# A change to a kernel

A Trainium2 kernel in raw Bass. Each change is traced through the code before it is run; then its result is given, and at the end why.

## The inputs

From the reference program:

~~~python
D_MODEL = 1024
BATCH = 1
SEQ = 1024
DEPTH = 1
RET_HEADS = 4
RET_QK_DIM = D_MODEL // RET_HEADS
RET_V_DIM = 2 * RET_QK_DIM
RET_QK_WIDTH = RET_HEADS * RET_QK_DIM
RET_V_WIDTH = RET_HEADS * RET_V_DIM
RET_CHUNK = 128
ROPE_BASE = 10000.0
LRU_WIDTH = D_MODEL
LRU_BLOCK = 256
LRU_BLOCKS = LRU_WIDTH // LRU_BLOCK
LRU_CONV = 4
LRU_C = 8.0
FFN_HIDDEN = ((8 * D_MODEL // 3 + 255) // 256) * 256
FFN_CONV = 3
NORM_EPS = 1e-6
GN_EPS = 1e-5
IN_SIZES = (RET_QK_WIDTH, RET_QK_WIDTH, RET_V_WIDTH, RET_V_WIDTH, LRU_WIDTH, LRU_WIDTH, D_MODEL, D_MODEL)
IN_WIDTH = sum(IN_SIZES)
SPLIT_POINTS = [int(v) for v in np.cumsum(IN_SIZES)[:-1]]
kernel_name = "hybrid_retention_rglru_convffn"
_drawn_inputs = setup_inputs
def setup_inputs(seed: int = 0) -> dict:
    key = jax.random.key(seed)
    ks = jax.random.split(key, 24)
    f = jnp.float32
    def nrm(k, shape, scale):
        return jax.random.normal(k, shape, f) * scale
    u = jax.random.uniform(ks[12], (DEPTH, LRU_WIDTH), f, 0.9, 0.999)
    a0 = u ** (1.0 / LRU_C)
    return {
        "x": nrm(ks[0], (BATCH, SEQ, D_MODEL), 1.0),
        "in_norm_g": 1.0 + nrm(ks[1], (DEPTH, D_MODEL), 0.02),
        "w_in": nrm(ks[2], (DEPTH, D_MODEL, IN_WIDTH), D_MODEL ** -0.5),
        "ret_gn_g": 1.0 + nrm(ks[3], (DEPTH, RET_V_WIDTH), 0.02),
        "w_ret_o": nrm(ks[4], (DEPTH, RET_V_WIDTH, D_MODEL), RET_V_WIDTH ** -0.5),
        "lru_conv_w": nrm(ks[5], (DEPTH, LRU_CONV, LRU_WIDTH), LRU_CONV ** -0.5),
        "lru_conv_b": nrm(ks[6], (DEPTH, LRU_WIDTH), 0.02),
        "lru_w_a": nrm(ks[7], (DEPTH, LRU_BLOCKS, LRU_BLOCK, LRU_BLOCK), LRU_BLOCK ** -0.5),
        "lru_b_a": nrm(ks[8], (DEPTH, LRU_BLOCKS, LRU_BLOCK), 0.02),
        "lru_w_i": nrm(ks[9], (DEPTH, LRU_BLOCKS, LRU_BLOCK, LRU_BLOCK), LRU_BLOCK ** -0.5),
        "lru_b_i": nrm(ks[10], (DEPTH, LRU_BLOCKS, LRU_BLOCK), 0.02),
        "lru_a_param": jnp.log(a0) - jnp.log1p(-a0),
        "w_rnn_o": nrm(ks[13], (DEPTH, LRU_WIDTH, D_MODEL), LRU_WIDTH ** -0.5),
        "w_out": nrm(ks[14], (DEPTH, D_MODEL, D_MODEL), D_MODEL ** -0.5),
        "ffn_norm_g": 1.0 + nrm(ks[15], (DEPTH, D_MODEL), 0.02),
        "w_up": nrm(ks[16], (DEPTH, D_MODEL, 2 * FFN_HIDDEN), D_MODEL ** -0.5),
        "ffn_conv_w": nrm(ks[17], (DEPTH, FFN_CONV, 2 * FFN_HIDDEN), FFN_CONV ** -0.5),
        "ffn_conv_b": nrm(ks[18], (DEPTH, 2 * FFN_HIDDEN), 0.02),
        "w_down": nrm(ks[19], (DEPTH, FFN_HIDDEN, D_MODEL), FFN_HIDDEN ** -0.5),
        "final_norm_g": 1.0 + nrm(ks[20], (D_MODEL,), 0.02),
    }
def setup_inputs(seed=0):
    import zlib
    import numpy as np
    out = dict(_drawn_inputs(seed))
    spreads = {}
    factors = {'in_norm_g': 3.117,
     'ret_gn_g': 8.0,
     'lru_b_a': 54.286,
     'lru_b_i': 40.632,
     'ffn_norm_g': 11.371,
     'ffn_conv_b': 11.302,
     'final_norm_g': 8.7,
     'lru_conv_b': 3.65}
    for name, (base, spread) in spreads.items():
        noise = np.random.default_rng([zlib.crc32(name.encode()), seed]).standard_normal(out[name].shape)
        drawn = base * np.exp(spread * noise) if base else spread * noise
        out[name] = __import__('jax').numpy.asarray(drawn.astype(out[name].dtype))
    for name, factor in factors.items():
        out[name] = (out[name] * factor).astype(out[name].dtype)
    return out
~~~

## The kernel

This version passes the check below. Parts that the changes do not touch are left out, as marked.

~~~python
import concourse.bass as bass
from concourse import mybir
F32 = mybir.dt.float32
F32R = mybir.dt.float32r
ALU = mybir.AluOpType
ACT = mybir.ActivationFunctionType
P = 128
D = 1024
S = 1024
KT = D // P
HALF = 512
HEADS = 4
# ... lines 13 to 16 left out
BC = 256
# ... lines 18 to 25 left out
D_W = ["b11", "t4", "t2", "t1", "t3", "b22", "b21"]
D_BANK = [0, 4, 0, 4, 0, 4, 0]
D_FIRST = [True, True, False, True, False, False, True]
D_LAST = [False, True, False, False, True, True, True]
D_ORDER = [4, 5, 6, 7, 0, 1, 2, 3]
# ... lines 31 to 37 stand in the diff
LRU_BLOCKS = 4
NORM_EPS = 1e-6
GN_EPS = 1e-5
HI, LO = 0, 1
# ... lines 42 to 52 left out
O_KT = D // P // 2
O_PIECES = 8
O_W = ["b11", "b21", "t2", "t1", "b22", "t3", "t4"]
# ... lines 56 to 91 left out
def build(nc, a):
    ds = bass.ds
    top = [nc.sbuf_base + (-nc.sbuf_base) % 64]
    def at(name, shape, dt, offset):
        n = 4
        for x in shape[1:]:
            n *= x
        assert offset + n <= nc.sbuf_top, (name, offset + n - nc.sbuf_top)
        return nc.alloc_sbuf_tensor_at(name, shape, dt, offset=offset), offset + n
# ... lines 101 to 114 left out
    WS = top[0]
    ws = fixed("ws", [P, 2, 2, BE], F32R)
    K1 = 1024
    A = top[0] + (-top[0]) % 1024
    B = A + 64 * 1024
    C = B + 64 * 1024
    x_in, e = at("x_in", [P, 4, D], F32, B)
    xn_in, _ = at("xn_in", [P, 4, D], F32, e)
    x_late, _ = at("x_late", [P, 4, D], F32, B + 48 * K1)
    xt1, _ = at("xt1", [P, KT, HALF], F32, B)
    c12f, _ = at("c12f", [P, 4, HALF], F32, C + 16 * K1 + 512)
    ones, e = at("ones", [P, P], F32, C)
    rsb, _ = at("rsb", [P, 4, P], F32, e)
    actv, _ = at("actv", [P, 2, 2, 2, 4, HALF], F32R, A)
# ... lines 129 to 133 left out
    gws, _ = at("gws", [P, 2, 4 * BC], F32R, e)
    stg, _ = at("stg", [P, 2, S], F32, e)
    wq, _ = at("wq", [P, 4, BC], F32, C + 16 * K1)
    stage, _ = at("stage", [P, 2, 4 + S], F32, A21)
# ... lines 138 to 140 left out
    yr, _ = at("yr", [P, 2, 2, KT, HALF], F32R, B)
    xc, e = at("xc", [P, 2, 2, S], F32, B)
    gel, e = at("gel", [P, 2, 2, S], F32, e)
    xcs, _ = at("xcs", [P, 2, 2, S], F32R, e)
# ... lines 145 to 147 left out
    yacc, _ = at("yacc", [P, KT, S], F32, A)
# ... lines 149 to 161 left out
    tr, _ = at("tr", [P, 4, 4, BC], F32, A21)
# ... lines 163 to 165 left out
    mq, _ = at("mq", [P, 5, O_KT, HALF], F32, A + 48 * K1)
    msg, e = at("msg", [P, 6, HALF], F32, C)
    mrb, e = at("mrb", [P, 6, HALF], F32, e)
    msx, _ = at("msx", [P, 4, HALF], F32, B + 24 * K1)
    x1, _ = at("x1", [P, KT, D], F32, B + 32 * K1)
    xn1, _ = at("xn1", [P, KT, D], F32, A + 16 * K1)
# ... lines 172 to 178 left out
    caf, e = at("caf", [P, 4, HALF], F32, B + 32 * K1)
    cbf, e = at("cbf", [P, 4, HALF], F32, e)
    xs, _ = at("xs", [P, 7, 2, 4, HALF], F32R, A)
    A11, A12, A22, S2, S1, S3, S4 = 0, 6, 4, 2, 5, 1, 3
    s3f, e = at("s3f", [P, 4, HALF], F32, A + 48 * K1)
    s1f, _ = at("s1f", [P, 4, HALF], F32, e)
    a22f, e = at("a22f", [P, 4, HALF], F32, R0)
    fst, _ = at("fst", [P, 2, 2, 4 + S], F32, e)
    t4x, _ = at("t4x", [P, 2, 4, P], F32R, e)
    a11f, e = at("a11f", [P, 4, HALF], F32, e + 8 * K1)
    a12f, e = at("a12f", [P, 4, HALF], F32, e + 512)
# ... lines 190 to 195 stand in the diff
    u1x = a12f[:, 3, :]
    tt = [None, None]
    tt[0], _ = at("tt0", [P, 2, 4, P], F32, e)
    wx, e = at("wx", [P, 7, 2, 4, P], F32R, WS)
    tt[1], _ = at("tt1", [P, 2, 4, P], F32, e)
    tq, _ = at("tq", [P, 4, BC], F32, A21 + 12 * K1)
    wsd = [at(f"wsd{u}", [P, 2, 3, HALF], F32R, A + (0, 86)[u] * K1)[0] for u in range(2)]
    hsd = [at(f"hsd{u}", [P, 2, 3, HALF], F32R, A + (100, 32)[u] * K1)[0] for u in range(2)]
    hq = [at(f"hq{q}", [P, KD, HALF], F32, o)[0] for q, o in enumerate((A + 64 * K1, WS, R0, R0 + 22 * K1))]
    xb = [at(f"xb{h}", [P, 4, D], F32, A + (12, 44)[h] * K1)[0] for h in range(2)]
    gbc, e = at("gbc", [P, D], F32, A + 28 * K1)
    sqr, _ = at("sqr", [P, 2, D], F32, WS + 22 * K1)
# ... lines 208 to 233 left out
    sem = {n: nc.alloc_semaphore(n) for n in names}
# ... lines 235 to 247 left out
 "whole": ("wa_lo", 1), "neg_in": ("rb_ps", 1), "a12_in": ("rb", 4), "a11_in": ("q_hi", 4), "s4_f": ("nsp_done", 16), "s3_f": ("nhi_done", 16), "out_t": ("sp_st", 2), "out_done": ("const_in", 32)}
# ... lines 249 to 265 left out
    def split_hi(act, pair, slot, n=BE):
        act.wait_ge(raw_in[slot], pair * 32 + 32)
        act.wait_ge(blk[slot], pair + 1)
        act.activation(ws[:, slot, HI, 0:n], raw[:, slot, 0:n], ACT.Copy).then_inc(w_hi[slot], 1)
# ... lines 270 to 280 left out
        pe.matmul(out, w(HI), x(HI), start=first, stop=False, skip_group_check=True)
        pe.matmul(out, w(HI), x(LO), start=False, stop=False, skip_group_check=True)
        return pe.matmul(out, w(LO), x(HI), start=False, stop=last, skip_group_check=True)
    def feature_jobs(pe, slot, src, bank0, before, done, around=None, late_first=False):
# ... lines 285 to 313 left out
    IN_PREP = {"b1": 1, "t4": 2, "t2": 3, "t13": 4, "b22": 5}
# ... lines 315 to 324 left out
    PREP = {(0, "b1"): 1, (1, "b1"): 2, (0, "t4"): 3, (0, "t2"): 4, (1, "t4"): 5, (0, "t13"): 6, (1, "t2"): 7,
            (0, "b22"): 8, (1, "t1"): 9, (1, "t3"): 10, (1, "b22"): 11}
    STEADY = {"b1": 1, "t4": 2, "t13": 3, "t2": 4, "b22": 4}
    def prepared(b, group):
# ... lines 329 to 335 stand in the diff
            return COPIES[b, which]
        return b * 4 + (which + 1)
    def produced(b, q, plain=False):
        if isinstance(b, int) and b < 2 and not plain:
            return ORDER01.index((b, q)) + 1
        return b * 7 + (q + 1)
    def out_at(i):
        return *divmod(i - R_CHUNKS, 2), slice(2 * (i % 2), 2 * (i % 2) + 2)
    def chunk_left(eng, i):
# ... lines 345 to 348 left out
        else:
            p, c, _ = out_at(i)
# ... lines 351 to 361 left out
    def raw_view(u):
        return raw[:, u, :].rearrange("p (k c) -> p k c", k=KT)
    def raw_half(u, cols):
        return raw_view(u)[:, :, cols].rearrange("p (h k) c -> p h k c", h=2)
    M0, M1 = slice(0, P), slice(P, 2 * P)
# ... lines 367 to 410 left out
    with block:
        @block.sync
        def _(sp_):
# ... lines 414 to 434 left out
            def load_in(b):
# ... lines 436 to 441 left out
                else:
                    sp_.wait_ge(sem["f_lo"], in_prepared(b - 2, "b22"))
# ... lines 444 to 467 left out
            def load_wq(j):
                k, cols = j // 2, j % 2 * BC
                sp_.wait_ge(sem["tq_out"], 16 * (W_TILES + j))
                for slot, r, h in ((0, 1, 1), (1, 0, 1), (2, 0, 0), (3, 1, 0)):
                    row, col = (r * O_KT + k) * P, h * HALF + cols
                    sp_.dma_start(wq[:, slot, :], w_o[row:row + P, col:col + BC]).then_inc(sem["tq_in"], 16)
            w_to = a["w_ret_o"][0]
            def reto_pieces(j):
                k, cols, v = j // 2, j % 2 * BC, j % 4
                if j == 0:
                    sp_.wait_ge(sem["rot_done"], 16)
                    sp_.wait_ge(sem["tq_out"], 16 * W_TILES)
# ... lines 480 to 500 left out
            for n in range(LRU_BLOCKS):
# ... lines 502 to 508 left out
                if WO_AT[n - 1] and n:
                    sp_.wait_ge(sem["tq_out"], 16 * (W_TILES + WO_AT[n - 1][-1] + 1))
# ... lines 511 to 524 left out
                for j in WO_AT[n][:2]:
                    sp_.wait_ge(sem["gw_sp"], n + 2)
                    load_wq(j)
            for slot in range(2):
                load_columns(sp_, LAST_PAIR, slot, w_in, LAST_COL + slot * BC)
            sp_.wait_ge(sem["gi_ps"], 4 * LRU_BLOCKS)
            w_ro = a["w_rnn_o"][0]
# ... lines 532 to 539 stand in the diff
            tokens = scr_v.rearrange("(c p) n -> p c n", p=P)
            def chunk_load(r):
                h, j = STEPS[r]
# ... lines 543 to 586 left out
            def reto_w(i):
# ... lines 588 to 593 left out
                if name[0] == "t":
                    src = scr_q[{"t3": 0, "t1": 1, "t2": 2, "t4": 3}[name], k.start * P:k.stop * P, :]
# ... lines 596 to 601 left out
                rows = scr_yg[(k_half * R_KT + k0) * P:(k_half * R_KT + k1) * P, token_half * HALF:(token_half + 1) * HALF]
                sp_.dma_start(yq[q][:, k0:k1, :], rows.rearrange("(k p) s -> p k s", p=P)).then_inc(late_sem(name), 16)
# ... lines 604 to 614 stand in the diff
                h, j = STEPS[r]
                chunk_load(r)
# ... lines 617 to 702 left out
            sp_.wait_ge(sem["f_lo"], prepared(0, "b22") + W_L)
            load_up(2, 0)
            sp_.wait_ge(sem["f_lo"], prepared(1, "b22") + W_L)
            load_up(3, 1)
            with sp_.Fori(2, GROUPS) as g:
                for u in range(2):
                    b = g * 2 + u
                    sp_.wait_ge(sem["f_lo"], prepared(b - 2, "b22") + W_L)
                    load_up(b, u)
            def down_w(i):
                p, c, k0, n = down_at(i)
                u, name = i % 2, D_W[p]
                if i < 2:
                    sp_.wait_ge(sem["f_lo"], prepared(BLOCKS - 2 + i, "b22") + W_L)
# ... lines 717 to 735 left out
            sp_.wait_ge(sem["f_pr"], produced(BLOCKS - 1, 2) + W_P)
            down_h(0, 0, 0, 0, 2, "h11a")
            down_h(0, 0, 0, 2, 4, "h11b")
            sp_.wait_ge(sem["f_pr"], produced(BLOCKS - 1, 4) + W_P)
            down_h(0, 0, 0, 4, 11, "h11c")
            down_w(2)
            sp_.wait_ge(sem["f_pr"], produced(BLOCKS - 1, 6) + W_P)
# ... lines 743 to 785 left out
        def _(pool):
# ... lines 787 to 806 left out
            def store_wq(j):
                k, cols = j // 2, j % 2 * BC
                pool.wait_ge(sem["tq_st"], 3 * (W_TILES + j) + 3)
                pool.dma_start(scr_o[:, k * P:(k + 1) * P, cols:cols + BC].rearrange("q p c -> p q c"), wq[:, :, :]
                               ).then_inc(sem["tq_out"], 16)
# ... lines 812 to 847 left out
            def state_lo(h, j):
                slot = j % 2
                pool.wait_ge(sem["s_hi"], h * 7 + j + 1)
                pool.tensor_tensor(state_s[:, slot, LO, :, :], state[:, :, :], state_s[:, slot, HI, :, :].bitcast(F32),
                                   ALU.subtract).then_inc(sem["s_sp"], 1)
            RNNO_LO_AT = {4: (0, 1), 5: (1, 2), 6: (2, 3), 7: (3, 4)}
            def rnno_w_lo(h, j):
# ... lines 855 to 860 left out
                last = pool.tensor_tensor(ws[:, s_, LO, cols], raw[:, s_, cols], ws[:, s_, HI, cols].bitcast(F32), ALU.subtract)
                if q1 == 4:
                    last.then_inc(w_split[s_], 1)
            store_wq(WO_AT[-1][2])
# ... lines 865 to 871 stand in the diff
                h, j = STEPS[r]
                lo_parts(r)
# ... lines 874 to 896 left out
        def _(pe):
# ... lines 898 to 926 left out
            def in_product(b, q, u):
# ... lines 928 to 930 left out
                if q == 0:
                    pe.wait_ge(sem["f_lo"], in_prepared(b, "b1"))
# ... lines 933 to 937 left out
                elif q == 2:
                    pe.wait_ge(sem["f_lo"], in_prepared(b, "t4"))
                    if not early:
                        pe.wait_ge(sem["f_c"], b * 4 - 5)
                elif q == 3:
                    if early and b == 0:
                        pe.wait_ge(sem["q_st"], 5)
                    pe.wait_ge(sem["f_lo"], in_prepared(b, "t2"))
                    pe.wait_ge(sem["f_u"], b * 4 + 1)
                elif q == 4:
                    if early and b == 0:
                        pe.wait_ge(sem["q_st"], 7)
                    pe.wait_ge(sem["f_lo"], in_prepared(b, "t13"))
# ... lines 951 to 954 left out
                else:
                    if early and b == 0:
                        pe.wait_ge(sem["q_st"], 8)
                    pe.wait_ge(sem["f_lo"], in_prepared(b, "b22"))
# ... lines 959 to 963 left out
                last.then_inc(sem["f_pr"], 1)
# ... lines 965 to 1016 left out
            def rnno_unit(unit):
# ... lines 1018 to 1023 left out
                if unit == 0:
                    pe.wait_ge(sem["ys_sp"], KT + 2)
# ... lines 1026 to 1111 left out
            def reto(i, tiles):
                p, c, _ = reto_at(i)
# ... lines 1114 to 1144 left out
            def out(i, tiles=(0, 1, 2, 3)):
                p, c, _ = out_at(i)
# ... lines 1147 to 1172 left out
            def product(q, u, around=None, w=None):
# ... lines 1174 to 1181 left out
                last.then_inc(sem["f_pr"], 1)
            def block_waits(b, q, u):
                if q == 0:
                    pe.wait_ge(sem["f_lo"], prepared(b, "b1") + W_L)
# ... lines 1186 to 1190 left out
                elif q == 2:
                    pe.wait_ge(sem["f_lo"], prepared(b, "t4") + W_L)
                    if not (isinstance(b, int) and b < 2):
                        pe.wait_ge(sem["f_c"], b * 4 - 5 + W_C)
                elif q == 3:
                    pe.wait_ge(sem["f_lo"], prepared(b, "t2") + W_L)
                    pe.wait_ge(sem["f_u"], copied(b, U_P1) + W_U)
                elif q == 4:
                    pe.wait_ge(sem["f_lo"], prepared(b, "t1" if isinstance(b, int) and b == 1 else "t13") + W_L)
                    if not (isinstance(b, int) and b < 2):
                        pe.wait_ge(sem["f_c"], b * 4 - 4 + W_C)
                elif q == 5:
                    if isinstance(b, int) and b == 1:
                        pe.wait_ge(sem["f_lo"], prepared(b, "t3") + W_L)
                    pe.wait_ge(sem["f_u"], copied(b, U_U1) + W_U)
                else:
                    pe.wait_ge(sem["f_lo"], prepared(b, "b22") + W_L)
                    pe.wait_ge(sem["f_u"], copied(b, U_P5) + W_U)
            def part(b, q, u, around=None, w=None):
                block_waits(b, q, u)
                product(q, u, around, w)
# ... lines 1212 to 1218 left out
            part(0, 1, 0, w=bx[:, 0, 1])
# ... lines 1220 to 1228 left out
            part(1, 1, 1, w=bx[:, 1, 1])
            def from_slot(n):
                return lambda k: pe.wait_ge(sem["xs_lo"], n + k // 2)
            pe.wait_ge(sem["a22_in"], 4)
            pe.wait_ge(*late_count("s3_f", 4))
# ... lines 1234 to 1241 stand in the diff
            part(1, 5, 1)
            part(1, 6, 1)
            with pe.Fori(1, GROUPS) as g:
                for u in range(2):
                    for q in range(7):
                        part(g * 2 + u, q, u)
# ... lines 1248 to 1275 left out
        def _(act):
# ... lines 1277 to 1291 left out
            def late_hi(k):
                act.wait_ge(sem["xt1_f"], k + 1)
                act.activation(ax(HI, k, 1), xt1[:, k, :], ACT.Copy).then_inc(sem["nhi_done"], 1)
# ... lines 1295 to 1297 left out
            act.activation(ws[:, 0, HI, 0:BE // 2], raw[:, 0, 0:BE // 2], ACT.Copy).then_inc(sem["wa_hi"], 1)
# ... lines 1299 to 1303 left out
            act.activation(ws[:, 0, HI, BE // 2:], raw[:, 0, BE // 2:], ACT.Copy).then_inc(w_hi[0], 1)
# ... lines 1305 to 1325 left out
            def prep_hi(b, u, group):
                if group == "b1":
                    src, dst = raw_half(u, M0), wx[:, E_B11:E_B21 + 1, HI, :, :]
                elif group == "t4":
                    src, dst = raw_view(u)[:, 4:8, M0], wx[:, E_T4, HI, :, :]
                elif group == "t13":
                    src, dst = tt[u][:, :, :, :], wx[:, E_T1:E_T3 + 1, HI, :, :]
                elif group == "t1":
                    src, dst = tt[u][:, 0, :, :], wx[:, E_T1, HI, :, :]
                elif group == "t3":
                    src, dst = tt[u][:, 1, :, :], wx[:, E_T3, HI, :, :]
                elif group == "t2b22":
                    src, dst = raw_half(u, M1), wx[:, E_T2:E_B22 + 1, HI, :, :]
                elif group == "t2":
                    src, dst = raw_view(u)[:, 0:4, M1], wx[:, E_T2, HI, :, :]
                else:
                    src, dst = raw_view(u)[:, 4:8, M1], wx[:, E_B22, HI, :, :]
                act.activation(dst, src, ACT.Copy).then_inc(sem["f_hi"], 1)
            def comb_hi(dst, src, step):
                act.wait_ge(sem["q_st"], step)
                act.activation(dst, src[:, :, :], ACT.Copy).then_inc(sem["q_hi"], 1)
# ... lines 1347 to 1359 left out
            act.wait_ge(sem["f_t4"], 1)
# ... lines 1361 to 1367 left out
            def in_copy(b, u, which):
                q = (0, 3, 4, 5)[which]
                act.wait_ge(sem["f_pr"], produced(b, q, True))
                if which < 2 and b:
                    act.wait_ge(sem["f_c"], b * 4 - (3 if which == 0 else 0))
                act.activation(ub[:, which, :], ps[:, 4 * u + BANKS[q], :], ACT.Copy).then_inc(sem["f_u"], 1)
            IN_FUNC = {"g": ACT.Silu, "m": ACT.Sigmoid, "gr": ACT.Gelu_apprx_tanh}
            def in_out(b):
# ... lines 1376 to 1381 left out
                if kind == "g":
                    for m in range(2):
                        act.wait_ge(sem["o_act"], ACTED[b] + m + 1)
                        c = PRM["gn_g"] + (IN_COL[b] - COL_G) // P + m
                        act.activation(ost[:, u, m, :], ost[:, u, m, :], ACT.Copy, scale=prm[:, c:c + 1]).then_inc(
# ... lines 1387 to 1393 left out
            for b in range(IN_BLOCKS):
                u, more = b % 2, b + 1 < IN_BLOCKS
                early = b == 0 or IN_KIND[b - 1] == "xr"
                if b:
                    act.wait_ge(sem["f_t2"], b + 1)
                    act.wait_ge(sem["f_pr"], produced(b - 1, 6, True))
# ... lines 1400 to 1402 left out
                if more:
                    pair, slot = in_pair(b + 1)
                    act.wait_ge(raw_in[slot], pair * 32 + 32)
                    act.wait_ge(sem["f_pr"], produced(b, 1, True))
# ... lines 1407 to 1409 left out
                    act.wait_ge(sem["f_t4"], b + 2)
                    act.wait_ge(sem["f_pr"], produced(b, 2, True))
# ... lines 1412 to 1421 left out
                if more:
                    act.wait_ge(sem["f_t13"], b + 2)
                    act.wait_ge(sem["f_pr"], produced(b, 5, True))
# ... lines 1425 to 1439 left out
            for n in range(LRU_BLOCKS):
                i, u = V_PAIRS[0] + n, n % 2
                if n == 0:
                    act.wait_ge(sem["f_pr"], produced(IN_BLOCKS - 1, 6, True))
# ... lines 1444 to 1451 left out
                act.activation(gws[:, HI, :], graw[:, :], ACT.Copy).then_inc(sem["gw_hi"], 1)
# ... lines 1453 to 1455 left out
                act.activation(xcs[:, HI, :, :], xc[:, u, :, :], ACT.Copy).then_inc(sem["x_hi"], 1)
# ... lines 1457 to 1482 left out
            def yr_hi(t):
                act.wait_ge(sem[f"ys_in{t % 2}"], 16 * (t // 2 + 1))
                alone(act)
                act.activation(yr[:, :, HI, t, :], stg[:, t % 2, :].rearrange("p (h c) -> p h c", h=2), ACT.Copy).then_inc(sem["ys_hi"], 1)
# ... lines 1487 to 1500 left out
            def qk_hi(r):
# ... lines 1502 to 1505 left out
                act.activation(qkvs[:, slot, HI, QK_COLS], qkv[:, slot, QK_COLS], ACT.Copy).then_inc(sem["qhi"], 1)
            def v_hi(r):
                slot = r % 2
                act.activation(qkvs[:, slot, HI, V_COLS], qkv[:, slot, V_COLS], ACT.Copy).then_inc(sem["vhi"], 1)
# ... lines 1510 to 1514 left out
            def normalise(r):
                slot = r % 2
                if r >= 2:
                    act.wait_ge(sem["ont_ps"], r - 1)
# ... lines 1519 to 1524 stand in the diff
            def reto_w_hi(i):
                u = i % 2
# ... lines 1527 to 1531 left out
                act.activation(wsr[u][:, HI, :, :], out_raw(i), ACT.Copy).then_inc(late_sem("rw_hi"), 1)
            R_LOADS = {0: "y11", 1: "y22", 6: "y12"}
            R_FROM = {2: (1, "s2"), 3: (0, "s1"), 4: (2, "s3"), 5: (1, "s4")}
            def reto_y_hi(i):
# ... lines 1536 to 1543 left out
                act.activation(ysr[u][:, HI, :, :], yq[q][:, k, :], ACT.Copy).then_inc(late_sem("ry_hi"), 1)
# ... lines 1545 to 1551 left out
            for r in range(32):
# ... lines 1553 to 1555 left out
                act.activation(ktm[:, slot, HI, :], ps[:, 1, 0:QK], ACT.Copy).then_inc(sem["km_hi"], 1)
                act.wait_ge(sem["sc_mk"], r + 1)
                act.activation(scs[:, slot, HI, :], sc[:, slot, :], ACT.Copy).then_inc(sem["sc_hi"], 1)
# ... lines 1559 to 1566 left out
                if j < 7:
                    act.wait_ge(sem["t_done"], h * 7 + j + 1)
                    act.activation(state_s[:, slot, HI, :, :], state[:, :, :], ACT.Copy).then_inc(sem["s_hi"], 1)
                if j == 3 and h < 3:
# ... lines 1571 to 1573 left out
                    act.activation(ws[:, s_, HI, 0:BE // 2], raw[:, s_, 0:BE // 2], ACT.Copy).then_inc(late_sem("w_hi_a"), 1)
                if j == 5 and h < 3:
                    pair, s_ = rnno_pair(h + 1)
                    act.activation(ws[:, s_, HI, BE // 2:], raw[:, s_, BE // 2:], ACT.Copy).then_inc(w_hi[s_], 1)
# ... lines 1578 to 1585 left out
            def reto_copy(p):
                half, n = ((1, 0), (0, 0), (1, 1), (0, 1))[p]
                act.wait_ge(*late_count("r_b", 4 * p + 4))
                for q in range(2):
                    act.activation(yacc[:, 4 * n + 2 * q:4 * n + 2 * q + 2, half * HALF:(half + 1) * HALF],
                                   ps[:, D_BANK[p] + 2 * q:D_BANK[p] + 2 * q + 2, :], ACT.Copy).then_inc(sem["r_cp"], 1)
            def out_y_hi(i):
# ... lines 1593 to 1596 left out
                act.activation(ysr[u][:, HI, :, :], mq[:, O_FORM[p], k, :], ACT.Copy).then_inc(late_sem("ry_hi"), 1)
# ... lines 1598 to 1602 left out
            def norm2(t):
                act.wait_ge(sem["x1_done"], x1_count(t))
                norm_scale_act(act, x1, t, sem["ss_done"], sem["std_done"], xn1, KT)
            for i in range(R_CHUNKS, R_CHUNKS + O_CHUNKS):
# ... lines 1607 to 1615 left out
                elif i == R_CHUNKS + 12:
                    norm2(2)
                    norm2(3)
# ... lines 1619 to 1622 left out
            def s_hi(slot, src, ready):
                for c in range(2):
                    ready(c)
                    act.activation(xs[:, slot, HI, 2 * c:2 * c + 2, :], src[:, 2 * c:2 * c + 2, :], ACT.Copy).then_inc(
                        sem["xs_hi"], 1)
            for k in range(4):
                turned(k + 1)
                act.activation(a11f[:, k, :], ps[:, k, :], ACT.Copy, scale=gcol[k]).then_inc(late_sem("a11_in"), 1)
            s_hi(A11, a11f, lambda c: act.wait_ge(*late_count("a11_in", 2 * c + 2)))
            norm2(4)
# ... lines 1633 to 1642 stand in the diff
            prep_hi(0, 0, "t2")
            act.wait_ge(sem["f_t4"], 2 + W_T)
# ... lines 1645 to 1650 stand in the diff
                act.wait_ge(sem["f_pr"], produced(b, q) + W_P)
                if isinstance(b, int) and b == 1:
                    if which == U_U1:
                        dst = u1x
                        act.wait_ge(sem["xs_lo"], 14)
                    else:
                        act.wait_ge(sem["f_c"], {U_P1: 1, U_P5: 2, U_U2: 3}[which] + W_C)
                elif which < 2 and not (isinstance(b, int) and b == 0):
                    act.wait_ge(sem["f_c"], b * 4 - (3 if which == 0 else 0) + W_C)
                act.activation(dst, ps[:, 4 * u + BANKS[q], :], ACT.Copy).then_inc(sem["f_u"], 1)
            act.wait_ge(sem["x1_st2"], 16)
            for k in range(4):
                turned(8 + k + 1)
# ... lines 1664 to 1676 stand in the diff
            prep_hi(1, 1, "t1")
            act.wait_ge(sem["xs_lo"], 12)
            s_hi(S4, a12f, lambda c: act.wait_ge(*late_count("s4_f", c + 1)))
            copy_u(0, 0, U_U2)
            prep_hi(1, 1, "t3")
            copy_u(1, 1, U_P5)
            copy_u(1, 1, U_U1)
            act.wait_ge(sem["f_pr"], produced(0, 6) + W_P)
            prep_hi(1, 1, "b22")
# ... lines 1686 to 1701 left out
            def next_b1_hi(b, u):
                act.wait_ge(fraw[1 - u], (b + 1 if u else b) * 16 + 32)
                act.wait_ge(sem["f_pr"], produced(b, 1) + W_P)
                prep_hi(b + 1, 1 - u, "b1")
            def next_t4_hi(b, u):
                act.wait_ge(sem["f_t4"], b + 2 + W_T)
                act.wait_ge(sem["f_pr"], produced(b, 2) + W_P)
                prep_hi(b + 1, 1 - u, "t4")
            def next_t13_hi(b, u):
                act.wait_ge(sem["f_t13"], b + 2 + W_T)
                act.wait_ge(sem["f_pr"], produced(b, 5) + W_P)
# ... lines 1713 to 1718 left out
            def steady(b, u, more=True):
                second = isinstance(b, int) and b == 2
                act.wait_ge(sem["f_t2"], b + 1 + W_T)
                act.wait_ge(sem["f_pr"], produced(b - 1, 6) + W_P)
# ... lines 1723 to 1749 left out
            def down_w_hi(i):
# ... lines 1751 to 1753 left out
                if i < 2:
                    act.wait_ge(sem["f_pr"], produced(BLOCKS - 1, 4 if i else 0) + W_P)
# ... lines 1756 to 1763 left out
            def down_h_hi(i):
# ... lines 1765 to 1773 left out
                if i < 2:
                    act.wait_ge(sem["f_pr"], produced(BLOCKS - 1, 3 if i else 1) + W_P)
                else:
                    act.wait_ge(sem["d_b"], i - 1)
                act.activation(hsd[u][:, HI, 0:n, :], hq[q][:, k0:k0 + n, :], ACT.Copy).then_inc(sem["dh_hi"], 1)
# ... lines 1779 to 1807 left out
        def _(dve):
# ... lines 1809 to 1876 left out
            def combine_t2(b, u, w_t=W_T):
                r = raw_view(u)
                dve.wait_ge(sem["f_t13"], b + 1 + w_t)
                dve.tensor_tensor(r[:, 0:4, M1], r[:, 4:8, M1], tt[u][:, 0, :, :], ALU.subtract).then_inc(sem["f_t2"], 1)
            def combine_t4(b, u, w_t=W_T, lo=None):
                r = raw_view(u)
                dve.wait_ge(sem["f_t2"], b + 1 + w_t)
                dve.wait_ge(sem["f_lo"], lo if lo else prepared(b, "b1") + W_L)
                dve.tensor_tensor(r[:, 4:8, M0], r[:, 4:8, M0], r[:, 0:4, M1], ALU.subtract).then_inc(sem["f_t4"], 1)
            def prep_lo(b, u, group, hi_count=None):
                first = isinstance(b, int) and b < 2 and hi_count is None
                dve.wait_ge(sem["f_hi"], hi_count if hi_count else prepared(b, "t2" if group == "t2b22" else group) + W_L)
                if group == "b1":
                    src, dst, hi = raw_half(u, M0), wx[:, E_B11:E_B21 + 1, LO, :, :], wx[:, E_B11:E_B21 + 1, HI, :, :]
                elif group == "t4" and first and b == 1:
                    src, dst, hi = raw_view(u)[:, 4:8, M0], t4x[:, LO, :, :], t4x[:, HI, :, :]
                elif group == "t4":
                    src, dst, hi = raw_view(u)[:, 4:8, M0], wx[:, E_T4, LO, :, :], wx[:, E_T4, HI, :, :]
                elif group == "t13":
                    src, dst, hi = tt[u][:, :, :, :], wx[:, E_T1:E_T3 + 1, LO, :, :], wx[:, E_T1:E_T3 + 1, HI, :, :]
                elif group == "t1":
                    src, dst, hi = tt[u][:, 0, :, :], wx[:, E_T1, LO, :, :], wx[:, E_T1, HI, :, :]
                elif group == "t3":
                    src, dst, hi = tt[u][:, 1, :, :], wx[:, E_T3, LO, :, :], wx[:, E_T3, HI, :, :]
                elif group == "t2b22":
                    src, dst, hi = raw_half(u, M1), wx[:, E_T2:E_B22 + 1, LO, :, :], wx[:, E_T2:E_B22 + 1, HI, :, :]
                elif group == "t2":
                    src, dst, hi = raw_view(u)[:, 0:4, M1], wx[:, E_T2, LO, :, :], wx[:, E_T2, HI, :, :]
                else:
                    src, dst, hi = raw_view(u)[:, 4:8, M1], wx[:, E_B22, LO, :, :], wx[:, E_B22, HI, :, :]
                dve.tensor_tensor(dst, src, hi.bitcast(F32), ALU.subtract).then_inc(sem["f_lo"], 1)
# ... lines 1908 to 1969 left out
            def in_c(b, u, n):
                pair, kind = in_pair(b)[0], IN_KIND[b]
                if n == 0:
# ... lines 1973 to 1977 left out
                    dve.wait_ge(sem["f_pr"], produced(b, 1, True))
# ... lines 1979 to 1985 left out
                else:
                    dve.wait_ge(sem["f_pr"], produced(b, 6, True))
# ... lines 1988 to 1990 left out
            def combine(w, n):
                dve.wait_ge(sem["tq_in"], 64 * (n + 1))
                dve.tensor_tensor(w[:, 0:2, :], w[:, 0:2, :], w[:, 1:3, :], ALU.subtract).then_inc(sem["tq_st"], 1)
                dve.wait_ge(sem["tq_st"], 3 * n + 1)
                dve.tensor_tensor(w[:, 2, :], w[:, 0, :], w[:, 2, :], ALU.add).then_inc(sem["tq_st"], 1)
                dve.wait_ge(sem["tq_st"], 3 * n + 2)
                dve.tensor_tensor(w[:, 3, :], w[:, 3, :], w[:, 2, :], ALU.subtract).then_inc(sem["tq_st"], 1)
# ... lines 1998 to 2052 left out
            for n in range(LRU_BLOCKS):
# ... lines 2054 to 2057 left out
                dve.tensor_tensor(gws[:, LO, :], graw[:, :], gws[:, HI, :].bitcast(F32), ALU.subtract).then_inc(
# ... lines 2059 to 2080 left out
            for slot in range(2):
                split_after(split_lo, dve, i, slot)
                for t in range(4 * slot, 4 * slot + 4):
# ... lines 2084 to 2091 stand in the diff
                half, m = RNNO_JOBS[job]
                cols = slice(half * HALF, (half + 1) * HALF)
# ... lines 2094 to 2121 left out
            def gate(r):
                slot = r % 2
                if r >= 2:
                    dve.wait_ge(*late_count(f"yst{slot}", 16 * (r // 2)))
                dve.wait_ge(sem["ont_ps"], r + 1)
# ... lines 2127 to 2132 stand in the diff
                                  ALU.subtract).then_inc(sem["f_lo"], 1)
            def reto_w_lo(i):
                u = i % 2
                dve.wait_ge(*late_count("rw_hi", i + 1))
                dve.tensor_tensor(wsr[u][:, LO, :, :], out_raw(i),
                                  wsr[u][:, HI, :, :].bitcast(F32), ALU.subtract).then_inc(late_sem("rw_lo"), 1)
            def reto_y_lo(i):
# ... lines 2140 to 2142 left out
                dve.tensor_tensor(ysr[u][:, LO, :, :], yq[q][:, k, :], ysr[u][:, HI, :, :].bitcast(F32),
# ... lines 2144 to 2264 left out
            def out_add(p, half, n, q):
                dve.wait_ge(sem["o_ps"], 4 * p + 2 * q + 2)
                dve.wait_ge(sem["x_re"], 80 if half else 16)
                t, bank, cols = 4 * half + 2 * q, O_BANK[p] + 2 * q, slice(n * HALF, (n + 1) * HALF)
                dve.tensor_tensor(x1[:, t:t + 2, cols], x1[:, t:t + 2, cols], ps[:, bank:bank + 2, :], ALU.add
                                  ).then_inc(sem["x1_done"], 1)
# ... lines 2271 to 2275 left out
            def norm2(t):
                norm_apply_dve(dve, x1, xn1, t, sem["std_done"], sem["rs_done"], sem["xn_done"], KT)
            def s_lo(slot, src, c, count):
                dve.wait_ge(sem["xs_hi"], count)
                k = slice(2 * c, 2 * c + 2)
                dve.tensor_tensor(xs[:, slot, LO, k, :], src[:, k, :], xs[:, slot, HI, k, :].bitcast(F32),
                                  ALU.subtract).then_inc(sem["xs_lo"], 1)
# ... lines 2283 to 2301 left out
            out_add(0, 0, 0, 0)
            out_lo(i + 4)
            out_add(0, 0, 0, 1)
# ... lines 2305 to 2308 left out
            out_add(1, 0, 0, 0)
            out_add(1, 0, 0, 1)
            out_lo(i + 7)
            out_s4(0)
# ... lines 2313 to 2320 stand in the diff
                late_sem("neg_in"), 1)
            combine_t13(0, 0)
            combine_t2(0, 0)
            out_lo(i + 10)
            out_add(4, 0, 1, 0)
            out_add(4, 0, 1, 1)
            out_lo(i + 11)
            first_b1_lo(0)
            norm2(0)
            norm2(1)
            out_lo(i + 12)
            out_add(5, 1, 1, 0)
            out_add(5, 1, 1, 1)
            norm2(2)
            norm2(3)
# ... lines 2336 to 2338 left out
            s_lo(A11, a11f, 0, 1)
            out_last(0)
            s_lo(A11, a11f, 1, 2)
            out_last(1)
            norm2(4)
# ... lines 2344 to 2346 left out
            norm2(5)
            combine_t2(1, 1)
            combine_t4(1, 1)
            s_lo(A12, a12f, 0, 3)
            s_lo(A12, a12f, 1, 4)
            for t in range(6, 8):
                norm2(t)
# ... lines 2354 to 2359 stand in the diff
                dve.scalar_tensor_tensor(out=s3f[:, k, :], in0=ps[:, (5, 2, 3, 6)[k], :], scalar=neg_g[:, k:k + 1],
                                         in1=a11f[:, k, :], op0=ALU.mult, op1=ALU.add).then_inc(late_sem("s3_f"), 1)
            def combine_s2(c):
# ... lines 2363 to 2365 left out
                dve.tensor_tensor(a22f[:, k, :], a22f[:, k, :], s3f[:, k, :], ALU.subtract).then_inc(sem["s2_f"], 1)
            for k in range(4):
                combine_s3(k)
            s_lo(A22, a22f, 0, 5)
            s_lo(A22, a22f, 1, 6)
            combine_s2(0)
            combine_s2(1)
            def combine_s1(c):
                k = slice(2 * c, 2 * c + 2)
                dve.wait_ge(sem["s2_f"], c + 1)
                dve.tensor_tensor(s1f[:, k, :], a11f[:, k, :], a22f[:, k, :], ALU.add).then_inc(sem["s1_f"], 1)
# ... lines 2377 to 2385 stand in the diff
            def add_c11(b, u):
                dve.wait_ge(sem["f_pr"], produced(b, 1) + W_P)
                dve.wait_ge(sem["f_u"], copied(b, U_P1) + W_U)
                dve.tensor_tensor(fst[:, u, 0, 4:4 + HALF], ps[:, 4 * u + 1, :], ub[:, U_P1, :], ALU.add).then_inc(sem["f_c"], 1)
            def add_c22_c21(b, u):
                dve.wait_ge(sem["f_u"], copied(b, U_U2) + W_U)
                dve.tensor_tensor(fst[:, u, 1, 4 + HALF:], ub[:, U_U2, :], ub[:, U_P5, :], ALU.add).then_inc(sem["f_c"], 1)
                dve.tensor_tensor(fst[:, u, 0, 4 + HALF:], ps[:, 4 * u + 3, :], ub[:, U_U2, :], ALU.add).then_inc(sem["f_c"], 1)
            def add_c12(b, u):
                dve.wait_ge(sem["f_pr"], produced(b, 6) + W_P)
                dve.tensor_tensor(fst[:, u, 1, 4:4 + HALF], ps[:, 4 * u + 2, :],
                                  u1x if isinstance(b, int) and b == 1 else ub[:, U_U1, :], ALU.add).then_inc(sem["f_c"], 1)
            def conv_tap(b, u, m, q):
                dst, src = (vt if u else gt)[:, m, :], fst[:, u, m, 4 - q:4 - q + S]
# ... lines 2400 to 2407 left out
            def multiply(g):
                dve.wait_ge(sem["g_silu"], g * 2 + 2)
                dve.wait_ge(sem["conv_done"], g * 4 + 4)
# ... lines 2411 to 2417 stand in the diff
                k = slice(2 * c, 2 * c + 2)
                dve.tensor_tensor(a12f[:, k, :], a12f[:, k, :], a22f[:, k, :], ALU.subtract).then_inc(late_sem("s4_f"), 1)
            prep_lo(0, 0, "b22")
            prep_lo(1, 1, "t1")
            s_lo(S4, a12f, 0, 13)
            s_lo(S4, a12f, 1, 14)
            add_c22_c21(0, 0)
            prep_lo(1, 1, "t3")
            add_c12(0, 0)
            prep_lo(1, 1, "b22")
            def body(b, u, more=True):
# ... lines 2429 to 2433 left out
                add_c11(b, u)
# ... lines 2435 to 2629 left out
~~~

## The check

Each version is built for the chip and then run in the instruction-level simulator with its race detector on. The run must end, and the outputs must be finite and agree with the reference within bounds. A version can fail by a data race, a semaphore race, a deadlock, NaN or inf, wrong values, a read of memory that it has not written, or a refusal by the build. The simulator fills memory that was never written with NaN and refuses most reads of bytes that still belong to an earlier tile.

## Change 1, to the kernel above

~~~diff
--- before.py
+++ after.py
@@ -31,7 +31,7 @@
 W_TILES = 2 * KD
 W_AT = [0, 2, 4, 5, 6, 7] + list(range(8, 24))
 WO_TILES = 8
-WO_AT = [[], [0, 1], [2, 3], [4, 5, 6, 7]]
+WO_AT = [[0], [1, 2], [3, 4], [5, 6, 7]]
 W_ALL = W_TILES + WO_TILES
 IN_BLOCKS = 28
 W_T, W_L, W_P, W_U, W_C = IN_BLOCKS, 4 * IN_BLOCKS + 1, 7 * IN_BLOCKS, 4 * IN_BLOCKS, 4 * IN_BLOCKS
@@ -190,6 +190,7 @@
     gt, _ = at("gt", [P, 2, S], F32, R0)
     vt, _ = at("vt", [P, 2, S], F32, R0 + 24 * K1 + 512)
     rwo, _ = at("rwo", [P, 2, 2, HALF], F32, e)
+    t2x, _ = at("t2x", [P, 2, 4, P], F32R, A + 16 * K1)
     bx, _ = at("bx", [P, 2, 2, 2, 4, P], F32R, A + 80 * K1)
     ub, e = at("ub", [P, 4, HALF], F32, e)
     U_P1, U_U1, U_P5, U_U2 = 0, 1, 2, 3
@@ -329,7 +330,7 @@
         if isinstance(b, int) and b < 2:
             return PREP[b, group]
         return b * 4 + (STEADY[group] + 3)
-    ORDER01 = [(0, 0), (1, 0), (0, 1), (1, 1), (0, 2), (1, 2), (0, 3), (0, 4), (1, 3), (0, 5), (1, 4), (0, 6), (1, 5), (1, 6)]
+    ORDER01 = [(0, 0), (1, 0), (0, 1), (1, 1), (0, 2), (1, 2), (0, 3), (1, 3), (0, 4), (0, 5), (1, 4), (0, 6), (1, 5), (1, 6)]
     COPIES = {(0, U_P1): 1, (0, U_U1): 2, (1, U_P1): 3, (0, U_P5): 4, (0, U_U2): 5, (1, U_P5): 6, (1, U_U1): 7, (1, U_U2): 8}
     def copied(b, which):
         if isinstance(b, int) and b < 2:
@@ -532,8 +533,8 @@
             for t in range(KT):
                 if t == 4:
                     load_columns(sp_, PAIR_RNNO, 0, w_ro, 0)
-                if t in (0, 5):
-                    load_wq(WO_AT[-1][2 + t // 5])
+                if t == 0:
+                    load_wq(WO_AT[-1][2])
                 sp_.wait_ge(sem["ys_sp"], t + 1)
                 sp_.wait_ge(sem[f"ysto{t // 2 % 2}"], 16 * (t // 4 + 1))
                 sp_.dma_start(stg[:, t % 2, :], scr_y[t * P:(t + 1) * P, :]).then_inc(sem[f"ys_in{t % 2}"], 16)
@@ -604,11 +605,11 @@
             def stored_y(n):
                 for slot in range(2):
                     sp_.wait_ge(*late_count(f"yst{slot}", 16 * n))
-            sp_.wait_ge(sem["ys_sp"], KT + 2)
             for slot in range(2):
                 sp_.wait_ge(stored[slot], 16 * LAST_PAIR)
             chunk_load(0)
             chunk_load(1)
+            sp_.wait_ge(sem["ys_sp"], KT + 2)
             sp_.dma_start(stg[:, :, :], sg_rows(0)).then_inc(sem["sg_in"], 16)
             gate_load(0)
             for r in range(2, 32):
@@ -865,7 +866,6 @@
             store(LAST_PAIR, 0, rows(LAST_COL))
             lo_parts(0)
             lo_parts(1)
-            store_wq(WO_AT[-1][3])
             store(LAST_PAIR, 1, rows(LAST_COL + BC))
             state_lo(0, 0)
             for r in range(2, 32):
@@ -1234,8 +1234,8 @@
             part(0, 2, 0, from_slot(5))
             part(1, 2, 1, w=t4x)
             part(0, 3, 0, from_slot(7))
+            part(1, 3, 1, w=t2x)
             part(0, 4, 0, from_slot(9))
-            part(1, 3, 1)
             part(0, 5, 0, from_slot(11))
             part(1, 4, 1)
             part(0, 6, 0, from_slot(13))
@@ -1519,6 +1519,9 @@
                 act.wait_ge(sem["h_nb"], r + 1)
                 act.activation(on[:, slot, :], ps[:, 2, :], ACT.Identity, scale=hn[:, slot, 11:12],
                                bias=hn[:, slot, 12:13]).then_inc(sem["on_done"], 1)
+            def first_t2_hi():
+                act.wait_ge(sem["f_t4"], 2 + W_T)
+                act.activation(t2x[:, HI, :, :], raw_view(1)[:, 0:4, M1], ACT.Copy).then_inc(sem["f_hi"], 1)
             def first_b1_hi(b):
                 act.wait_ge(fraw[b], 32)
                 act.activation(bx[:, b, :, HI, :, :], raw_half(b, M0), ACT.Copy).then_inc(sem["f_hi"], 1)
@@ -1633,10 +1636,9 @@
             for k in range(4):
                 turned(4 + k + 1)
                 act.activation(a12f[:, k, :], ps[:, k, :], ACT.Copy, scale=gcol[4 + k]).then_inc(late_sem("a12_in"), 1)
-            norm2(5)
             act.wait_ge(sem["x1_st"], 32)
             s_hi(A12, a12f, lambda c: act.wait_ge(*late_count("a12_in", 2 * c + 2)))
-            for t in range(6, 8):
+            for t in range(5, 8):
                 norm2(t)
             act.wait_ge(sem["f_t4"], 1 + W_T)
             prep_hi(0, 0, "t4")
@@ -1645,6 +1647,7 @@
             act.wait_ge(sem["x1_st3"], 16)
             act.wait_ge(sem["xn_done"], 12)
             act.activation(t4x[:, HI, :, :], raw_view(1)[:, 4:8, M0], ACT.Copy).then_inc(sem["f_hi"], 1)
+            prep_hi(0, 0, "t13")
             def copy_u(b, u, which):
                 q = (0, 3, 4, 5)[which]
                 dst = ub[:, which, :]
@@ -1664,13 +1667,13 @@
                 act.activation(a22f[:, k, :], ps[:, (2, 3, 6, 7)[k], :], ACT.Copy, scale=gcol[4 + k]).then_inc(sem["a22_in"], 1)
             s_hi(A22, a22f, lambda c: act.wait_ge(sem["a22_in"], 2 * c + 2))
             copy_u(0, 0, U_P1)
-            prep_hi(0, 0, "t13")
+            first_t2_hi()
             s_hi(S2, a22f, lambda c: act.wait_ge(sem["s2_f"], c + 1))
             act.wait_ge(sem["f_pr"], produced(1, 1) + W_P)
             s_hi(S1, s1f, lambda c: act.wait_ge(sem["s1_f"], c + 1))
+            act.wait_ge(sem["f_pr"], produced(1, 3) + W_P)
             s_hi(S3, s3f, lambda c: act.wait_ge(*late_count("s3_f", 2 * c + 2)))
             copy_u(0, 0, U_U1)
-            prep_hi(1, 1, "t2")
             copy_u(1, 1, U_P1)
             copy_u(0, 0, U_P5)
             prep_hi(0, 0, "b22")
@@ -2084,8 +2087,8 @@
                     dve.wait_ge(sem["ys_hi"], t + 1)
                     dve.tensor_tensor(yr[:, :, LO, t, :], stg[:, t % 2, :].rearrange("p (h c) -> p h c", h=2),
                                       yr[:, :, HI, t, :].bitcast(F32), ALU.subtract).then_inc(sem["ys_sp"], 1)
-                    if t in (1, 7):
-                        combine(wq, W_TILES + WO_AT[-1][2 + t // 7])
+                    if t == 1:
+                        combine(wq, W_TILES + WO_AT[-1][2])
             def rnno_gated(q):
                 n, job = q // 4, q % 4
                 pair, slot = rnno_pair(n)
@@ -2127,6 +2130,10 @@
                 dve.wait_ge(sem[f"gr{slot}"], 16 * (r // 2 + 1))
                 dve.tensor_tensor(ych[:, slot, :, :], ps[:, 5, :].rearrange("p (m c) -> p m c", m=4), gch[:, slot, :, :],
                                   ALU.mult).then_inc(sem["y_done"], 1)
+            def first_t2_lo():
+                dve.wait_ge(sem["f_hi"], prepared(1, "t2") + W_L)
+                dve.tensor_tensor(t2x[:, LO, :, :], raw_view(1)[:, 0:4, M1], t2x[:, HI, :, :].bitcast(F32),
+                                  ALU.subtract).then_inc(sem["f_lo"], 1)
             def first_b1_lo(b):
                 dve.wait_ge(sem["f_hi"], prepared(b, "b1") + W_L)
                 dve.tensor_tensor(bx[:, b, :, LO, :, :], raw_half(b, M0), bx[:, b, :, HI, :, :].bitcast(F32),
@@ -2313,8 +2320,8 @@
             out_add(2, 0, 1, 0)
             out_add(2, 0, 1, 1)
             out_lo(i + 8)
+            out_add(3, 1, 1, 0)
             out_s4(1)
-            out_add(3, 1, 1, 0)
             out_add(3, 1, 1, 1)
             out_lo(i + 9)
             dve.tensor_scalar(neg_g[:, :], prm[:, PRM["ffn_g"]:PRM["ffn_g"] + KT], -1.0, None, ALU.mult).then_inc(
@@ -2354,6 +2361,7 @@
             prep_lo(0, 0, "t4")
             prep_lo(0, 0, "t2")
             prep_lo(1, 1, "t4")
+            prep_lo(0, 0, "t13")
             dve.wait_ge(*late_count("neg_in", 1))
             def combine_s3(k):
                 dve.wait_ge(sem["tr_ps"], 20 + k + 1)
@@ -2377,9 +2385,9 @@
             s_lo(S2, a22f, 0, 7)
             combine_s1(0)
             s_lo(S2, a22f, 1, 8)
-            prep_lo(0, 0, "t13")
+            first_t2_lo()
+            combine_s1(1)
             s_lo(S1, s1f, 0, 9)
-            combine_s1(1)
             dve.wait_ge(sem["s1_f"], 2)
             dve.wait_ge(sem["f_pr"], produced(1, 2) + W_P)
             dve.memset(fst[:, :, :, 0:4], 0.0)
@@ -2411,7 +2419,6 @@
                 dve.tensor_tensor(vt[:, :, :], vt[:, :, :], gt[:, :, :], ALU.mult).then_inc(sem["a_mul"], 1)
             s_lo(S1, s1f, 1, 10)
             add_c11(0, 0)
-            prep_lo(1, 1, "t2")
             s_lo(S3, s3f, 0, 11)
             s_lo(S3, s3f, 1, 12)
             for c in range(2):
~~~

### Trace

1. The diff, in order.
- `WO_AT` redistributes the eight `wq` tiles over the four LRU blocks; `t2x` (4 KiB at A+16K) is new; `ORDER01` puts (1,3) before (0,4).
- SP: one `load_wq` in the `KT` loop instead of two; the `ys_sp` wait moves below two `chunk_load` calls.
- Pool: one `store_wq` goes.
- PE: `part(1, 3, 1, w=t2x)` moves before `part(0, 4, 0, ...)`.
- ACT: `first_t2_hi` is new; `norm2(5)` moves; `prep_hi(0, 0, "t13")` moves up; a wait on `produced(1, 3)` appears before `s_hi(S3)`; `prep_hi(1, 1, "t2")` goes.
- DVE: one `combine` goes; `first_t2_lo` is new; `out_add(3,1,1,0)` and `out_s4(1)` swap; `prep_lo` t13 moves up; `combine_s1(1)` moves before `s_lo(S1,...,0,9)`; `prep_lo(1,1,"t2")` goes.

2. `WO_AT`: are all tiles still loaded, combined and stored once? The in-block loads `WO_AT[n][:2]` give 0; 1,2; 3,4; 5,6, and tile 7 is `WO_AT[-1][2]` in the tail. The tail combine at `t == 1` and the remaining `store_wq(WO_AT[-1][2])` both name 7. Tile 7's `combine` uses `tq_st` from 3*(W_TILES+7), consistent with three increments of one per tile. The middle combines and stores are in left-out lines, as is the source of the second `gw_sp` increment that n = 0 now needs. Nothing printed contradicts them.

3. SP's moved wait: `chunk_load(0)` and `(1)` now go before `ys_sp >= KT + 2`. The load into `stg` still follows that wait. The destinations and waits of `chunk_load` are partly left out, so a conflict with `yr` cannot be settled from the printed lines.

4. `t2x` bytes: 2*4*128*4 = 4096, so A+16K to A+20K. Two tensors share them.
- `xn1[:, 0, :]` is A+16K to A+20K. PE transposes read it. `combine_s3` waits `tr_ps` at 20+k+1 for the fourth group of four, which fits `turned(n)` being an offset of 8. Tile 0 is finished by the second group, and ACT has passed the third group (`turned(8 + k + 1)`) before `first_t2_hi`. That write is ordered.
- `xs` slot S3 = 1 is A+16K to A+32K, with HI at A+16K to A+24K. `s_hi(S3)` would overwrite `t2x`, and the new ACT wait on `produced(1, 3)` holds it until PE has read `t2x`. `s_lo(S3)` writes A+24K up and does not touch it.

5. Source of `t2x`: `raw_view(1)[:, 0:4, M1]`, written by `combine_t2(1, 1)`. `combine_t4(1,1)` waits for that through `f_t2`, and `first_t2_hi` waits `f_t4 >= 2 + W_T`. The LO half waits `f_hi >= PREP[1,"t2"] + W_L` = 7 + W_L. ACT's hi order is b1, b1, t4, t2, t4(1), t13, t2(1), b22, so positions 1 to 8 match `PREP`. DVE's lo order is the same. Both operands are F32/F32R in SBUF, legal for ACT and DVE.

6. The moved `prep_hi(0, 0, "t13")`: it reads `tt[0]`. ACT passed `f_t4 >= 1 + W_T`, whose chain goes through `f_t2` and `f_t13`, so `tt[0]` is complete. The `wx` destination lies in WS; ACT has done `norm2(7)`, which needs the last output sums, so the output products are over.

7. Does `ORDER01` match PE? PE runs ..., (1,2), (0,3), (1,3), (0,4), (0,5), (1,4), ... The list has (0,3) at index 6 and (1,3) at index 7, so `produced(0,3)` = 7 and `produced(1,3)` = 8, `produced(0,4)` = 9. It matches.

8. What does `part(1, 3, 1, w=t2x)` wait for? `part` calls `block_waits(b, q, u)`, and for q == 3 that is
`pe.wait_ge(sem["f_lo"], prepared(b, "t2") + W_L)` and `pe.wait_ge(sem["f_u"], copied(b, U_P1) + W_U)`.
With b = 1, `COPIES[1, U_P1]` = 3, so PE needs `f_u >= 3 + W_U`. The first phase supplies exactly 4*28 = `W_U` through `in_copy`. The remaining three come from `copy_u` (0,U_P1), (0,U_U1) and (1,U_P1), all on ACT.

9. Where are those on ACT? The new order is: `copy_u(0, 0, U_P1)`, `first_t2_hi()`, `s_hi(S2)`, wait `produced(1, 1)`, `s_hi(S1)`, `act.wait_ge(sem["f_pr"], produced(1, 3) + W_P)`, `s_hi(S3)`, `copy_u(0, 0, U_U1)`, `copy_u(1, 1, U_P1)`. At the new wait `f_u` is 1 + W_U. The wait wants `f_pr >= 8 + W_P`; after (0,3) PE has given 7 + W_P. The eighth increment is `product(3, 1)` of block 1, which stands behind `f_u >= 3 + W_U`. ACT's two missing copies stand behind its wait in the same in-order stream.

10. Can anything else lift either count? `f_pr` in this stretch is raised only by `product`'s last matmul, and PE cannot skip a semaphore wait to reach (0,4). `f_u` is raised by `copy_u` only, on ACT. In the old order the copies (0,U_U1) and (1,U_P1) had no wait on (1,3) ahead of them, so the cycle is new. DVE's `add_c11(0, 0)` needs only `f_u` 1 and cannot help.

11. Remaining: `combine_s1(1)` before `s_lo(S1,0)` only needs `s2_f` 2, already made. The `norm2(5)` move on ACT leaves the same calls in the same t order; DVE's interleaved S-splits wait on `xs_hi` 3 and 4 after `norm2(5)`. DVE's `norm2(5)` needs ACT's `norm2(5)`, which now follows `s_hi(A12)`. That needs `a12_in` and `x1_st`, neither dependent on norm 5 for first-half tokens. No cycle appears there in the printed lines.

12. Weighing: steps 2 and 3 leave possible conflicts in unseen lines; steps 8 to 10 give a cycle on every schedule. PE waits for ACT's third copy and ACT waits for PE's eighth product. The forecast is that the run stops with PE at (1,3) and ACT before `s_hi(S3)`.

Verdict before the run: it deadlocks (chance of passing: 3 in 100).

### Result

The version deadlocked.

~~~text
DeadlockException: Deadlock detected!
simulate(): machine quiescent with 41 timeline(s) still parked — deadlock:
  core 0 I-10027: parked on SemWait { wait: SyncWait { sync_type: semaphore, id: 235, ant_name: Some("f_pr"), wait_mode: sem_ge_imm, wait_value: Some(204), wait_reg: None }, receive_overhead_ns: 4 }
  core 0 I-1094: parked on SemWait { wait: SyncWait { sync_type: semaphore, id: 234, ant_name: Some("f_lo"), wait_mode: sem_ge_imm, wait_value: Some(121), wait_reg: None }, receive_overhead_ns: 0 }
  core 0 I-13287: parked on SemWait { wait: SyncWait { sync_type: semaphore, id: 224, ant_name: Some("xs_hi"), wait_mode: sem_ge_imm, wait_value: Some(11), wait_reg: None }, receive_overhead_ns: 7 }
[cut]
~~~

## Trying a fix

Steps 8 to 10 found it: `f_pr` 204 is ACT's wait for (1,3), 8 + 196; `xs_hi` 11 is DVE behind the unissued S3 split. PE's parked wait is cut. ACT must supply copies 2 and 3 before waiting.

~~~diff
--- before.py
+++ after.py
@@ -1672,8 +1672,8 @@
             act.wait_ge(sem["f_pr"], produced(1, 1) + W_P)
             s_hi(S1, s1f, lambda c: act.wait_ge(sem["s1_f"], c + 1))
+            copy_u(0, 0, U_U1)
+            copy_u(1, 1, U_P1)
             act.wait_ge(sem["f_pr"], produced(1, 3) + W_P)
             s_hi(S3, s3f, lambda c: act.wait_ge(*late_count("s3_f", 2 * c + 2)))
-            copy_u(0, 0, U_U1)
-            copy_u(1, 1, U_P1)
             copy_u(0, 0, U_P5)
             prep_hi(0, 0, "b22")
~~~

`copy_u(0, 0, U_U1)` needs only product (0,3). `copy_u(1, 1, U_P1)` needs `f_c` from `add_c11(0, 0)`, which DVE reaches once the S1 splits, already issued by ACT, are there. PE then gets `f_u` 3 and finishes (1,3) before S3 covers `t2x`. Copy counts keep their order. The risk is a later fault in left-out lines that the deadlock hid; none shows in the printed ones, so a pass is likely. Chance of passing: 86 in 100.

The patched version passed the check.

The run confirms that with copies 2 and 3 issued before the wait on (1,3) the cycle is gone, and it shows no second fault; the patched version was not run on a chip. The patch cures the fault and keeps every line of the change. ACT's S3 split gives up its place ahead of the two copies, but it already had to wait for (1,3), which needs both. The printed lines show no second place to mend.

## Why change 1 failed

The rule comes from the code: each engine's stream blocks at an unmet wait, so an increment that a product needs may not stand behind a wait for that product. Before the change (1, 3) read its weights from `wx`, so S3's write needed no wait on it. A chip would hang too (not run); the Trainium skill's page on debugging hangs names unsatisfiable semaphore waits.

The trace in hindsight. Steps 8 to 10 decided it, and they hold. One sentence in step 4 is false: "Two tensors share them". The printed allocations also put `actv`, `yacc` and `xb[0]` over A+16K to A+20K. The step did not check them, though the patched version keeps `t2x` there and passes. Steps 2 and 3 left the middle combines, the second `gw_sp` increment and `chunk_load`'s destinations open. The patched version keeps those edits, so the check finds no fault there. Step 4 rested on an unseen `turned` for its claim that tile 0 of `xn1` is finished, and the check finds no fault there either. No version was run on a chip.

To carry over. When a wait on another engine's work is added to an engine's stream, as here to protect a reused buffer, list what that work itself waits for, directly or through a third engine, and check that none of it is issued behind the new wait in the same stream. When a copy is moved forward to break such a cycle, follow its own wait as well, here `f_c`.
